# A change to a kernel

A Trainium2 kernel in Tile. Each change is traced through the code before it is run; then its result is given, and at the end why.

## The inputs

From the reference program:

~~~python
D_MODEL = 1024
BATCH = 1
SEQ = 2048
DEPTH = 2
N_A_LAYERS = DEPTH // 2
N_B_LAYERS = DEPTH - N_A_LAYERS
LRU_WIDTH = D_MODEL * 3 // 2
LRU_BLOCKS = 16
LRU_BLOCK_W = LRU_WIDTH // LRU_BLOCKS
CONV_WIDTH = 4
LRU_C = 8.0
N_Q_HEADS = 16
N_KV_HEADS = 2
GROUP = N_Q_HEADS // N_KV_HEADS
HEAD_DIM = 64
ATT_WIDTH = N_Q_HEADS * HEAD_DIM
WINDOW = 128
BLOCK = 128
EPS = 1e-6
kernel_name = "yoco_rglru_swa_sink_alibi_trunk"
_drawn_inputs = setup_inputs
def setup_inputs(seed: int = 0) -> dict:
    key = jax.random.key(seed)
    ks = jax.random.split(key, 20)
    nA, nB, R, D = N_A_LAYERS, N_B_LAYERS, LRU_WIDTH, D_MODEL
    f32 = jnp.float32
    nrm = lambda k, shape, s: jax.random.normal(k, shape, f32) * s
    x = jax.random.normal(ks[0], (BATCH, SEQ, D), f32)
    a_norm_g = 1.0 + nrm(ks[1], (nA, D), 0.02)
    a_w_in = nrm(ks[2], (nA, D, 2 * R), D ** -0.5)
    a_conv_w = nrm(ks[3], (nA, CONV_WIDTH, R), CONV_WIDTH ** -0.5)
    a_conv_b = nrm(ks[4], (nA, R), 0.01)
    a_gate_r_w = nrm(ks[5], (nA, LRU_BLOCKS, LRU_BLOCK_W, LRU_BLOCK_W), LRU_BLOCK_W ** -0.5)
    a_gate_r_b = nrm(ks[6], (nA, R), 0.01)
    a_gate_i_w = nrm(ks[7], (nA, LRU_BLOCKS, LRU_BLOCK_W, LRU_BLOCK_W), LRU_BLOCK_W ** -0.5)
    a_gate_i_b = nrm(ks[8], (nA, R), 0.01)
    a8 = jax.random.uniform(ks[9], (nA, R), f32, 0.9, 0.999)
    a0 = a8 ** (1.0 / LRU_C)
    a_lambda = jnp.log(a0) - jnp.log1p(-a0)
    a_w_out = nrm(ks[10], (nA, R, D), R ** -0.5)
    kv_norm_g = 1.0 + nrm(ks[11], (D,), 0.02)
    w_kv = nrm(ks[12], (D, 2 * N_KV_HEADS * HEAD_DIM), D ** -0.5)
    k_norm_g = 1.0 + nrm(ks[13], (HEAD_DIM,), 0.02)
    b_norm_g = 1.0 + nrm(ks[14], (nB, D), 0.02)
    b_w_in = nrm(ks[15], (nB, D, 2 * ATT_WIDTH), D ** -0.5)
    q_norm_g = 1.0 + nrm(ks[16], (nB, HEAD_DIM), 0.02)
    sinks = nrm(ks[17], (nB, N_Q_HEADS), 0.5)
    b_w_out = nrm(ks[18], (nB, ATT_WIDTH, D), ATT_WIDTH ** -0.5)
    return {"x": x, "a_norm_g": a_norm_g, "a_w_in": a_w_in, "a_conv_w": a_conv_w,
            "a_conv_b": a_conv_b, "a_gate_r_w": a_gate_r_w, "a_gate_r_b": a_gate_r_b,
            "a_gate_i_w": a_gate_i_w, "a_gate_i_b": a_gate_i_b, "a_lambda": a_lambda,
            "a_w_out": a_w_out, "kv_norm_g": kv_norm_g, "w_kv": w_kv, "k_norm_g": k_norm_g,
            "b_norm_g": b_norm_g, "b_w_in": b_w_in, "q_norm_g": q_norm_g, "sinks": sinks,
            "b_w_out": b_w_out}
def setup_inputs(seed=0):
    import zlib
    import numpy as np
    out = dict(_drawn_inputs(seed))
    spreads = {}
    factors = {'a_norm_g': 5.232,
     'a_gate_r_b': 8.0,
     'a_gate_i_b': 8.0,
     'kv_norm_g': 8.0,
     'k_norm_g': 8.0,
     'b_norm_g': 8.0,
     'q_norm_g': 8.0,
     'sinks': 64.0}
    for name, (base, spread) in spreads.items():
        noise = np.random.default_rng([zlib.crc32(name.encode()), seed]).standard_normal(out[name].shape)
        drawn = base * np.exp(spread * noise) if base else spread * noise
        out[name] = __import__('jax').numpy.asarray(drawn.astype(out[name].dtype))
    for name, factor in factors.items():
        out[name] = (out[name] * factor).astype(out[name].dtype)
    return out
~~~

## The kernel

This version passes the check below. Parts that the changes do not touch are left out, as marked.

~~~python
import itertools
import math
from contextlib import ExitStack
import numpy as np
import concourse.bass as bass
import concourse.tile as tile
from concourse import mybir
from concourse.masks import make_identity
from concourse._compat import with_exitstack
F32 = mybir.dt.float32
F16 = mybir.dt.float16
BF16 = mybir.dt.bfloat16
I32 = mybir.dt.int32
U32 = mybir.dt.uint32
AF = mybir.ActivationFunctionType
ALU = mybir.AluOpType
AX = mybir.AxisListType
P = 128
S = 2048
D = 1024
R = 1536
NB = S // P
KD = D // P
KR = R // P
CH = 512
NCH = S // CH
NTRI = 4
HEADS = 16
HD = 64
EPS = 1e-6
GCOLS = 480
NEG = -3.0e38
LEAD = 25852
PAIR, GAPS = 440, (1000, 800)
TIMES = ((3400, 2618, 5141, 853), (3000, 7453, 7241, 5986), (0, 3400, 8541, 853), (0, 853, 853, 7653))
RANK = (4, 4, 0, 1, 0, 5, 1, 5, 4, 1, 3, 3, 5, 1)
RATE = (3, 3, 3, 2)
LATE = (0, 0, 0, 300, -100, 200)
F2AHEAD = 200
LO_POOL = (1, 2)
AHEAD = (200, 200, 200)
X_RING = (0, 1, 4)
HL_RING = (2, 3, 5)
LN2_15 = 15.0 * math.log(2.0)
ACT_, DVE_, POOL_, SP_ = range(4)
WAKE = 60
class Flag:
    def __init__(self, plan):
        self.plan, self.t, self.queue = plan, None, []
    def set(self):
        self.t = self.plan.now
        for chain, rank in self.queue:
            self.plan.step(chain, rank, self.t)
class Plan:
    def __init__(self):
        self.now = 0.0
        self.free = [0.0] * 4
        self.port = [0.0] * 4
        self.table = None
        self.asks = []
        self.n = 0
    def go(self, chain, rank):
        self.step(chain, rank, self.now + WAKE)
    def step(self, chain, rank, t):
        now, self.now = self.now, t
        r = next(chain, None)
        while r is not None and not isinstance(r, Flag) and r[0] is None:
            self.n += 1
            self.asks.append((t + r[1], rank, self.n, chain, (None, 0)))
            self.now = now
            return
        if isinstance(r, Flag):
            if r.t is None:
                r.queue.append((chain, rank))
            else:
                self.n += 1
# ... lines 77 to 81 left out
    def begin(self, ask):
        t, rank, n, chain, r = ask
        e = r[0]
        if e is None:
            return t
        t = max(t, self.free[e])
        if len(r) > 2 and r[2]:
            t = max(t, self.port[DVE_ + POOL_ - e])
        if len(r) > 3 and self.table not in (None, r[3]):
            t += 1280
        return t
# ... lines 93 to 123 left out
        assert all(h is None for h in heads), "the plan is stuck"
@with_exitstack
def trunk(ctx, tc, x, wA, gw, par, gains, woA, wkv, wB, woB, vec, alib, out):
    nc = tc.nc
    act, dve, pool, pe = nc.scalar, nc.vector, nc.gpsimd, nc.tensor
    cp = ctx.enter_context(tc.tile_pool(name="cp", bufs=1))
    wp = ctx.enter_context(tc.tile_pool(name="wp", bufs=1))
    xk = ctx.enter_context(tc.tile_pool(name="xk", bufs=1))
    xpool = ExitStack()
    xp = xpool.enter_context(tc.tile_pool(name="xn", bufs=1))
    tmp = [xp]
    dr = ctx.enter_context(tc.tile_pool(name="dr", bufs=1, space=bass.MemoryType.DRAM))
    psA = ExitStack()
    tpb = [2]
    psum = [psA.enter_context(tc.tile_pool(name="psA", bufs=1, space=bass.MemoryType.PSUM))]
    id16 = xp.tile([P, P], F16, name="id16")
    make_identity(nc, id16)
    id32 = xp.tile([P, P], F32, name="id32")
    make_identity(nc, id32)
    ones = cp.tile([P, P], F32, name="ones")
    dve.memset(ones, 1.0)
    mhalf = cp.tile([P, HEADS], F32, name="mhalf")
    dve.memset(mhalf, -0.5)
    gain = xp.tile([P, 3 * KD], F32, name="gain")
    nc.scalar.dma_start(gain, gains)
    gabs = xp.tile([P, 3 * KD], F32, name="gabs")
    dve.scalar_tensor_tensor(gabs, gain, -1.0, gain, ALU.mult, ALU.max)
    pr = xp.tile([P, KR, 8], F32, name="pr")
    yD = dr.tile([NB, P, KR, P], F32, name="yD")
    x1D = dr.tile([NB, P, D], F32, name="x1D")
    def pst(shape, dt, tag, name, bufs):
        return psum[0].tile(shape, dt, tag=tag, name=name, bufs=bufs)
    cnt = [0]
    def uniq(s):
        cnt[0] += 1
        return f"{s}_{cnt[0]}"
    def f2_turn(mx, n):
        tp = pst([n, P], F32, "tp", uniq("f2t"), 2)
        pe.transpose(tp, mx, id32)
        return tp
    def f2_round(tp, n):
        m1 = xp.tile([n, 1], F32, tag="f2m", name=uniq("f2m"), bufs=2)
        dve.tensor_reduce(m1, tp, AX.X, ALU.max)
        m2 = xp.tile([n, 1], F32, tag="f2n", name=uniq("f2n"), bufs=2)
        dve.tensor_scalar(m2, m1, 1e-30, None, ALU.max)
        m3 = xp.tile([n, 1], F32, tag="f2o", name=uniq("f2o"), bufs=2)
        dve.tensor_scalar(m3.bitcast(U32), m2.bitcast(U32), 0x7F800000, None, ALU.bitwise_and)
        dg = xp.tile([n, n], F32, tag="f2d", name=uniq("f2d"), bufs=2)
        dve.tensor_scalar(dg, id32[:n, :n], m3, None, ALU.mult)
        return dg
    def f2_back(dg, n):
        bp = pst([P, n], F32, "tp", uniq("f2b"), 2)
        pe.matmul(bp, ones[:n, :], dg, start=True, stop=True)
        return bp
    def floor2(mx, n, keep):
        with tc.high_priority(offset=F2AHEAD):
            dve.tensor_copy(keep, f2_back(f2_round(f2_turn(mx, n), n), n))
    def floor2_apart(mx, n, keep, t1, t2):
        for _ in range(t1):
            yield 1
        with tc.issue_after(lastmm[0].ins):
            tp = f2_turn(mx, n)
        yield 1
        dg = f2_round(tp, n)
        for _ in range(t2):
            yield 1
        with tc.issue_after(lastmm[0].ins):
            bp = f2_back(dg, n)
        dve.tensor_copy(keep, bp)
    lastmm = [None]
    def col(name, n=1):
        return tmp[0].tile([P, n], F32, tag=f"{name}{n}", name=uniq(name), bufs=2)
    def mm(o, lhsT, rhs, start, stop):
        lastmm[0] = pe.matmul(o, lhsT, rhs, start=start, stop=stop, skip_group_check=True)
    cb2 = xp.tile([P, 2], F32, name="cb2")
    cneg = xp.tile([P, KR], F32, name="cneg")
    chalf = xp.tile([P, KR], F32, name="chalf")
    def conv_bounds():
        cabs = xp.tile([P, KR, 5], F32, name="cabs")
        dve.scalar_tensor_tensor(cabs, pr[:, :, 0:5], -1.0, pr[:, :, 0:5], ALU.mult, ALU.max)
        csum = xp.tile([P, KR], F32, name="csum")
        dve.tensor_reduce(csum, cabs[:, :, 0:4], AX.X, ALU.add)
        cmx = xp.tile([P, 2], F32, name="cmx")
        dve.tensor_reduce(cmx[:, 0:1], csum, AX.X, ALU.max)
        dve.tensor_reduce(cmx[:, 1:2], cabs[:, :, 4], AX.X, ALU.max)
        floor2(cmx, 2, cb2)
    def decay():
        nlam = xp.tile([P, KR], F32, name="nlam")
        lamv = pr[:, :, 7]
        dve.tensor_scalar(nlam, lamv, -1.0, None, ALU.mult)
        nal = xp.tile([P, KR], F32, name="nal")
        dve.tensor_tensor(nal, nlam, lamv, ALU.min)
        ee = xp.tile([P, KR], F32, name="ee")
        act.activation(ee, nal, AF.Exp)
        e2 = xp.tile([P, KR], F32, name="e2")
        dve.tensor_scalar(e2, ee, 2.0, None, ALU.add)
        e3 = xp.tile([P, KR], F32, name="e3")
        dve.reciprocal(e3, e2)
        sv = xp.tile([P, KR], F32, name="sv")
        dve.tensor_tensor(sv, ee, e3, ALU.mult)
        s2 = xp.tile([P, KR], F32, name="s2")
        dve.tensor_tensor(s2, sv, sv, ALU.mult)
        hn = xp.tile([P, KR], F32, name="hn")
# ... lines 227 to 231 left out
        sp = xp.tile([P, KR], F32, name="sp")
# ... lines 233 to 236 left out
    def wtile(name):
        return wp.tile([P, 2, 3072], F16, tag="W", name=name, bufs=4)
    def absmax_rows(src, nk, gcol, dest):
        a = col("amx", nk)
        dve.tensor_reduce(a, src, AX.X, ALU.max, apply_absolute_value=True)
        dve.tensor_tensor(a, a, gabs[:, gcol : gcol + nk], ALU.mult)
        dve.tensor_reduce(dest, a, AX.X, ALU.max)
    def row_scales(nk, gcol, inv):
        gs = col("gs", nk)
        dve.tensor_scalar(gs, gain[:, gcol : gcol + nk], inv, 16384.0, ALU.mult, ALU.mult)
        return gs
    def split_flat(src, scale, hi, lo):
        act.activation(hi, src, AF.Copy, scale=scale)
        dve.scalar_tensor_tensor(lo, src, scale, hi, ALU.mult, ALU.subtract)
    def rstd10(ss, eng):
        var = col("var")
        eng.tensor_scalar(var, ss, 1.0 / D, EPS, ALU.mult, ALU.add)
        rs = col("rs")
        pool.tensor_tensor(rs, var, mhalf[:, 0:1], ALU.pow)
        r10 = col("r10")
        eng.tensor_scalar(r10, rs, 1024.0, None, ALU.mult)
        return r10
    def normalize(xb, hi, lo, rs=pool):
        ss = col("ss")
        act.activation(lo.bitcast(BF16), xb, AF.Square, accum_out=ss)
        split_flat(xb, rstd10(ss, rs), hi, lo)
    def transpose_to(parts, dest):
        for w in range(2):
            tp = pst([P, KD, P], F16, "tp", uniq("xt"), tpb[0])
            for k in range(KD):
                pe.transpose(tp[:, k], parts[w][:, k * P : (k + 1) * P], id16)
            if w == 0:
                act.copy(dest[:, w], tp)
            else:
                dve.tensor_copy(dest[:, w], tp)
    def flip(src, dest):
        nc.sync.dma_start_transpose(dest, src)
    def run_side(side, n, late=0):
        with tc.high_priority(offset=-late):
            for _ in range(n):
                if next(side, None) is None:
                    return
    def drain(g):
        for _ in g or ():
            pass
    PASSES = ((0, 0), (0, 1), (1, 0))
    p1pool = ExitStack()
    p1 = p1pool.enter_context(tc.tile_pool(name="p1", bufs=1, side="right"))
    ymx = xp.tile([P, NCH, KR], F32, name="ymx")
    xnT = [(xk if c > 1 else xp).tile([P, 2 * KD * CH], F16, name=f"xnT{c}") for c in range(NCH)]
    xnV = [t.rearrange("p (w k n) -> p w k n", w=2, k=KD) for t in xnT]
    uhist = xp.tile([P, KR, 3], F32, name="uhist")
    hlast = xp.tile([P, KR], F32, name="hlast")
    def stx(name, shape, dt=F32):
        return p1.tile(shape, dt, tag="st", name=uniq(name), bufs=3)
    def load_x(c, b, dst):
        nc.sync.dma_start(dst, x[c * CH + b * P : c * CH + (b + 1) * P, :])
    def turn_x(c, b, parts):
        transpose_to(parts, xnV[c][:, :, :, b * P : (b + 1) * P])
    def xparts():
        return tuple(p1.tile([P, D], F16, tag=f"ri{w}", name=uniq("xri"), bufs=4) for w in range(2))
    def load_ring(p):
        if p < NB - 4:
            load_x(1 + p // 4, p % 4, xb0[X_RING[p % 3]])
    def norm_chunk(c):
        for b in range(CH // P):
            p = 4 * (c - 1) + b
            if p:
                load_ring(p + 2)
                yield 1
            t = xb0[HL_RING[p % 3]].bitcast(F16)
            normalize(xb0[X_RING[p % 3]], t[:, 0:D], t[:, D : 2 * D])
            flip(t, xnV[c].rearrange("p w k n -> p (w k) n")[:, :, b * P : (b + 1) * P])
            yield 1
    def load_part(g, part, h, t):
        c0 = part * R + g * 384
        nc.sync.dma_start(t, wA[:, c0 : c0 + 384].rearrange("(k p) c -> p k c", p=P)[:, 4 * h : 4 * h + 4])
    def part_loads(g, part):
        st = [stx("st", [P, 4, 384]) for _ in range(2)]
        for h in range(2):
            load_part(g, part, h, st[h])
        return st
    def part_max(st, m):
        mx = col("mx", 2)
        for h in range(2):
            absmax_rows(st[h], 4, 4 * h, mx[:, h : h + 1])
            yield 1
        dve.tensor_reduce(m, mx, AX.X, ALU.max)
    def split_part(part, W, st, pw):
        inv = col("inv")
        dve.reciprocal(inv, pw)
        gs = row_scales(KD, 0, inv)
        w = wtile(uniq("w")).rearrange("p a (k c) -> p a k c", k=KD)
        W["w%d" % part], W["p%d" % part] = w, pw
        for k in range(KD):
            split_flat(st[k // 4][:, k % 4], gs[:, k : k + 1], w[:, 0, k], w[:, 1, k])
            if k % 2:
                yield 1
    def gates_load(g):
        st = stx("gst", [P, 2 * GCOLS])
        nc.sync.dma_start(st, gw[g])
        return st
    def split_gates(W, st, pw):
        inv = col("inv")
        dve.reciprocal(inv, pw)
        sc = col("gsc")
        dve.tensor_scalar(sc, inv, 16384.0, None, ALU.mult)
        w = p1.tile([P, 2, 2, GCOLS], F16, tag="gw", name=uniq("gw"), bufs=2)
        for i in range(2):
            split_flat(st[:, i * GCOLS : (i + 1) * GCOLS], sc, w[:, 0, i], w[:, 1, i])
            yield 1
        W["gt"], W["pg"] = w, pw
    def scales_x(g, W):
# ... lines 350 to 362 left out
        cw = xp.tile([P, 3, 5], F32, tag="cwS", name=uniq("cwS"), bufs=2)
# ... lines 364 to 368 left out
    def scales_g(W):
        rsc = col("rsc")
        dve.tensor_scalar(rsc, W["pb"], W["pg"], 2.0**-28, ALU.mult, ALU.mult)
        gsc = col("gsc2")
        dve.tensor_scalar(gsc, W["p1"], 2.0**-24, None, ALU.mult)
        W["rsc"], W["gsc"] = rsc, gsc
    def prep(g, W):
# ... lines 376 to 395 left out
        scales_g(W)
    def proj(w, j, c, name):
        o = pst([P, CH], F32, "mm", name, 6)
        n = 0
        for wi, xi in PASSES:
            for k in range(KD):
                mm(o, w[:, wi, k, j * P : (j + 1) * P], xnV[c][:, xi, k, :], n == 0, n == 3 * KD - 1)
                n += 1
        return o
# ... lines 405 to 420 left out
    def unit(g, c, W):
        xs, hls, gss = [], [], []
        b3 = p1.tile([P, 2, CH], F16, tag="b3", name=uniq("b3"), bufs=2)
        def inx(j):
            t = 3 * g + j
            o = first[j] if first else proj(W["w0"], j, c, uniq("pu"))
            with tc.high_priority(offset=AHEAD[0]):
                u = p1.tile([P, CH + 3], F32, tag="u", name=uniq("u"), bufs=3)
# ... lines 429 to 435 left out
                xc = p1.tile([P, CH], F32, tag="xc", name=uniq("xc"), bufs=4)
# ... lines 437 to 440 left out
                hl = p1.tile([P, 2, CH], F16, tag="hl", name=uniq("hl"), bufs=4)
# ... lines 442 to 447 left out
        def ing(j):
            o = proj(W["w1"], j, c, uniq("pg"))
            with tc.high_priority(offset=AHEAD[1]):
                gs = p1.tile([P, CH], F32, tag="gs", name=uniq("gs"), bufs=4)
                act.activation(gs, o, AF.Silu, scale=W["gsc"])
            gss.append(gs)
        def gate(w):
# ... lines 455 to 464 left out
            for j in range(3):
                t = 3 * g + j
                v = p1.tile([P, CH], F32, tag=f"ri{w}", name=uniq("ri"), bufs=4)
# ... lines 468 to 471 left out
        def decayed(ra):
            qs = []
            for j in range(3):
                t = 3 * g + j
                q = p1.tile([P, CH], F32, tag="q", name=uniq("q"), bufs=3)
# ... lines 477 to 484 left out
        def recur(j, a, i, q):
            t = 3 * g + j
            dve.scalar_tensor_tensor(i, xs[j], W["isig"], i, ALU.mult, ALU.mult)
            dve.scalar_tensor_tensor(q, a, 1.0, q, ALU.add, ALU.mult)
            dve.tensor_tensor(i, i, q, ALU.mult)
            h = p1.tile([P, CH], F32, tag="h", name=uniq("h"), bufs=2)
            init = 0.0 if c == 0 else hlast[:, t : t + 1]
            dve.tensor_tensor_scan(h, a, i, init, ALU.mult, ALU.add)
            if c + 1 < NCH:
                pool.tensor_copy(hlast[:, t : t + 1], h[:, CH - 1 : CH])
            return h
        def emit_y(j, h):
            t = 3 * g + j
            gs = gss[j]
            dve.tensor_tensor(gs, h, gs, ALU.mult)
            dve.tensor_reduce(ymx[:, c, t : t + 1], gs, AX.X, ALU.max, apply_absolute_value=True)
            pool.dma_start(
                yD[4 * c : 4 * c + 4, :, t, :].rearrange("b p n -> p b n"),
                gs.rearrange("p (b n) -> p b n", n=P),
            )
# ... lines 505 to 546 left out
    def first_side():
        m = col("m", 2)
        yield from part_max(st0[2:4], m[:, 0:1])
        dve.tensor_reduce(m[:, 1:2], g0, AX.X, ALU.max, apply_absolute_value=True)
        pw = col("pw1", 2)
        floor2(m, 2, pw)
        yield from split_part(1, W0, st0[2:4], pw[:, 0:1])
        load_ring(2)
        yield from split_gates(W0, g0, pw[:, 1:2])
        decay()
        scales_g(W0)
    def ahead(loads, n):
        q, loads = [], list(loads)
        for _ in range(len(loads)):
            while len(q) <= n and loads:
                q.append(loads.pop(0)())
            yield q.pop(0)
    def wo_load(k):
        st = stx("wst", [P, D])
        nc.sync.dma_start(st, woA[k * P : (k + 1) * P, :])
        return st
    def wo_tiles():
        return ahead([lambda k=k: wo_load(k) for k in range(KR)], 2)
    def w_out_scale():
        omx = xp.tile([P, KR], F32, name="omx")
        tiles = wo_tiles()
# ... lines 573 to 582 left out
        iwo = xp.tile([P, 1], F32, name="iwo")
# ... lines 584 to 586 left out
    def w_out_prep(q):
        w = wtile(uniq("wo")).rearrange("p a (k c) -> p a k c", k=3)
        wo.append(w)
        for k in range(3):
            st = next(wos)
            yield 1
            split_flat(st, swo, w[:, 0, k], w[:, 1, k])
    def y_scales(c0, c1):
        n = c1 - c0
        ym = col("ym", n)
        dve.tensor_reduce(ym, ymx[:, c0:c1], AX.X, ALU.max)
        yield from floor2_apart(ym, n, py[:, c0:c1], 4, 6)
        iy = col("iy", n)
        dve.reciprocal(iy, py[:, c0:c1])
        dve.tensor_scalar(sy[:, c0:c1], iy, 16384.0, None, ALU.mult)
        if c1 == NCH:
            dve.tensor_scalar(cA[:, c0:c1], py[:, c0:c1], pwo, 2.0**-28, ALU.mult, ALU.mult)
    pwo = xp.tile([P, 1], F32, name="pwo")
    swo = xp.tile([P, 1], F32, name="swo")
    py, sy, cA = (xp.tile([P, NCH], F32, name=n) for n in ("py", "sy", "cA"))
    W = W0
    for g in range(NTRI):
# ... lines 609 to 633 left out
        W = Wn
# ... lines 635 to 637 left out
    bw = ctx.enter_context(tc.tile_pool(name="bw", bufs=1, side="right", reuse_waits="tile"))
    wq = [bw.tile([P, 2, 2, 2 * D], F16, name=f"wq{i}") for i in range(4)]
    wk = bw.tile([P, 2, KD, 256], F16, name="wk")
    vecs = bw.tile([P, 144], F32, name="vecs")
    xT = [bw.tile([P, 2 * KD, P], F16, name=f"xT{i}") for i in range(2)]
    nc.sync.dma_start(vecs, vec)
    pBs = bw.tile([P, 4], F32, name="pBs")
    pB = {k: pBs[:, i : i + 1] for i, k in enumerate(("kv", "q", "g", "o"))}
    swb = bw.tile([P, 1], F32, name="swb")
# ... lines 647 to 654 left out
        yh = [xnT[b % 2][:, h0 + i * KR * P : h0 + (i + 1) * KR * P] for i in range(2)]
# ... lines 656 to 675 left out
    def bstage():
        stg[0] += 1
        i = stg[0] % 4
        return xnT[3].bitcast(F32)[:, i * D : (i + 1) * D]
    def load_kv(i):
        st = bstage().rearrange("p (k c) -> p k c", k=4)
        nc.sync.dma_start(st, wkv.rearrange("(k p) c -> p k c", p=P)[:, 4 * i : 4 * i + 4])
        return st
    def load_row(w, k, c0):
        st = bstage()
        nc.sync.dma_start(st, w[k * P : (k + 1) * P, c0 : c0 + D])
        return st
# ... lines 688 to 690 left out
    def prep_B():
        mx = col("bmx", 2)
        m4 = col("m", 4)
        mq = xp.tile([P, 3, KD], F32, name="mq")
# ... lines 695 to 704 left out
        tiles = ahead(kv_loads + wB_loads, 3)
# ... lines 706 to 715 left out
        gsb = [xp.tile([P, KD], F32, name=f"gsb{h}") for h in range(2)]
# ... lines 717 to 731 left out
    ws = wspool.enter_context(tc.tile_pool(name="ws", bufs=1))
    def orow(wi, k):
        i = 2 * (k % 4) + wi
        return xnT[2 + k // 4][:, i * D : (i + 1) * D]
    def ws_load(k):
        st = ws.tile([P, D], F32, tag="ws", name=uniq("ws"), bufs=2)
        nc.sync.dma_start(st, woB[k * P : (k + 1) * P, :])
        return st
    def prep_out():
        for k, st in enumerate(ahead([lambda k=k: ws_load(k) for k in range(KD)], 1)):
            yield 1
            split_flat(st, swb, orow(0, k), orow(1, k))
            yield 1
    side = itertools.chain(y_scales(2, NCH), prep_B(), prep_out())
    for b in range(NB):
        for _ in out_block(b):
            run_side(side, 2 if b else 0, LATE[5])
        if b == NB - 3:
            drain(side)
            fx = ws.tile([P, D], F32, tag="ws", name="fx", bufs=2)
            nc.sync.dma_start(fx, x1D[0])
            fh = ws.tile([P, D], F32, tag="ws", name="fh", bufs=2).bitcast(F16)
            normalize(fx, fh[:, 0:D], fh[:, D : 2 * D])
            flip(fh, xT[0])
    wspool.close()
    xpool.close()
    psA.close()
    psum[0] = ctx.enter_context(tc.tile_pool(name="psB", bufs=1, space=bass.MemoryType.PSUM, reuse_waits="tile"))
    p3 = ctx.enter_context(tc.tile_pool(name="p3", bufs=1, reuse_waits="tile"))
    tmp[0] = p3
    wA_, wB_, wC_, ppx = (wtile(n).rearrange("p a b -> p (a b)") for n in ("sq", "qy", "gg", "ppx"))
    sS = wA_[:, 0 : 4 * D].bitcast(F32).rearrange("p (h n) -> p h n", h=HEADS)
    qnS = wA_[:, 4 * D : 6 * D].bitcast(F32).rearrange("p (h d) -> p h d", h=HEADS)
    qhS = wB_[:, 0 : 2 * D].rearrange("p (h r d) -> p h r d", h=HEADS, r=2)
    yS = wB_[:, 2 * D : 4 * D].bitcast(F32)
    yhl = wB_[:, 4 * D : 6 * D]
    dummy = p3.tile([P, 2 * 512], F16, name="dummy")
    pool.memset(dummy, 0.0)
    gsS = [wC_[:, 2 * i * D : 2 * (i + 1) * D].bitcast(F32) for i in range(2)]
    ph1 = p3.tile([P, 2 * D], F16, name="ph1")
    phS = [t.rearrange("p (w h n) -> p w h n", w=2, h=8) for t in (wC_[:, 4 * D : 6 * D], ph1)]
    xhl = ppx[:, 0 : 2 * D]
    pTs = [ppx[:, 2 * n * D : 2 * (n + 1) * D].rearrange("p (w h n) -> p w h n", w=2, h=8) for n in (1, 2)]
    gg = p3.tile([P, HD], F32, name="gg")
    dve.scalar_tensor_tensor(gg, vecs[:, 0:64], 0.125, vecs[:, 64:128], ALU.mult, ALU.mult)
    ggm = p3.tile([P, 1], F32, name="ggm")
    dve.tensor_reduce(ggm, gg, AX.X, ALU.max, apply_absolute_value=True)
    dve.tensor_scalar(ggm, ggm, 2.0**-20, None, ALU.max)
    pgg = p3.tile([P, 1], F32, name="pgg")
    dve.tensor_scalar(pgg.bitcast(U32), ggm.bitcast(U32), 0x7F800000, None, ALU.bitwise_and)
    igg = p3.tile([P, 1], F32, name="igg")
    dve.reciprocal(igg, pgg)
    gk = p3.tile([P, HD], F32, name="gk")
    dve.tensor_scalar(gk, gg, igg, 2048.0, ALU.mult, ALU.mult)
    qsc = p3.tile([P, HEADS], F32, name="qsc")
    ssc = p3.tile([P, HEADS], F32, name="ssc")
    for h in range(0, HEADS, 2):
        pool.memset(qsc[:, h : h + 2], 2.0 ** (4 + h // 2))
        pool.memset(ssc[:, h : h + 2], 2.0 ** -(15 + h // 2))
    dve.tensor_scalar(ssc, ssc, pgg, None, ALU.mult)
    iss = p3.tile([P, 1], F32, name="iss")
    dve.tensor_scalar(iss, igg, 2.0**15, None, ALU.mult)
    al = p3.tile([P, 2 * P], F32, name="al")
    nc.sync.dma_start(al, alib)
    dve.tensor_scalar(al, al, iss, None, ALU.mult)
    negt = p3.tile([P, P], F32, name="negt")
    pool.affine_select(negt, ones, [[1, P]], ALU.is_gt, 0.0, base=0, channel_multiplier=-1)
    mask = p3.tile([P, P], I32, name="mask")
    dve.tensor_copy(mask, negt)
    dve.tensor_scalar(negt, negt, NEG, None, ALU.mult)
    def eps_of(key, name):
        i = p3.tile([P, 1], F32, name=name + "i")
        dve.reciprocal(i, pB[key])
        e = p3.tile([P, 1], F32, name=name)
        dve.tensor_scalar(i, i, 2.0**24, None, ALU.mult)
        dve.tensor_tensor(e, i, i, ALU.mult)
        dve.tensor_scalar(e, e, EPS, None, ALU.mult)
        return e
    epsk = eps_of("kv", "epsk")
    epsq = eps_of("q", "epsq")
    gscB = p3.tile([P, 1], F32, name="gscB")
    dve.tensor_scalar(gscB, pB["g"], 2.0**-24, None, ALU.mult)
    cB = p3.tile([P, 1], F32, name="cB")
    dve.tensor_scalar(cB, pB["o"], pB["kv"], 2.0**-31, ALU.mult, ALU.mult)
    st = [dict() for _ in range(NB)]
    bsf = lambda n: slice(8 * n, 8 * n + 8)
    flag = lambda: Flag(plan)
    plan = Plan()
    F = {k: [flag() for _ in range(NB)] for k in ("x1", "xT", "kT", "vt", "qT", "gs", "yT", "yfree", "q", "proj", "out")}
    H = {k: [flag() for _ in range(2 * NB)] for k in ("s", "cut", "pT", "pU", "sums", "gsr", "pv")}
    ring = {"mm": [], "s": [], "po": []}
    def slot(kind, bufs):
        r = ring[kind]
        return [r[-bufs]] if len(r) >= bufs else []
    def taken(kind):
        ring[kind].append(flag())
        return ring[kind][-1]
    def proj3(o, xt, w, n0, n1, nk=KD):
        d = 4 * (n1 - n0) / 2.4
        i = 0
        for xi, wi in PASSES:
            for k in range(nk):
                if i and i % 4 == 0:
                    yield [], d
                mm(o[0], xt[:, xi * nk + k, :], w(wi, k)[:, n0:n1], i == 0, i == 3 * nk - 1)
                i += 1
    def product(need, shape, xt, w, n0, n1, nk, then):
        yield need + slot("mm", 3), 4 * (n1 - n0) / 2.4
        o = [pst(shape, F32, "mm", uniq("pm"), 3)]
        free = taken("mm")
        yield from proj3(o, xt, w, n0, n1, nk)
        then(o[0], free)
    def qrow(wi, k):
        return wq[k // 2][:, wi, k % 2, :]
    def kvrow(wi, k):
        return wk[:, wi, k, :]
    def project(b):
        xt = xT[b % 2]
        yield from product([F["xT"][b]], [P, 256], xt, kvrow, 0, 256, KD, lambda o, f: plan.go(kv_chain(b, o, f), RANK[3]))
        st[b]["qparts"] = [flag() for _ in range(2)]
        for n in range(2):
            yield from product(
                [], [P, CH], xt, qrow, n * CH, n * CH + CH, KD, lambda o, f, n=n: plan.go(q_part(b, n, o, f), RANK[4])
            )
        plan.go(q_chain(b), RANK[5])
    def project_gate(b):
        xt = xT[b % 2]
        st[b]["gs"] = gsS[b % 2]
        st[b]["gparts"] = [flag() for _ in range(2)]
        for n in range(2):
            yield from product(
                [],
                [P, CH],
                xt,
                qrow,
                D + n * CH,
                D + n * CH + CH,
                KD,
                lambda o, f, n=n: plan.go(g_part(b, n, o, f), RANK[6]),
            )
        F["proj"][b].set()
    def finish(b):
        d = st[b]
        parts = d["parts"]
        nk = KD // parts
        for p in range(parts):
            for n in range(2):
                yt = d["yTt"][:, 2 * p * nk : 2 * (p + 1) * nk]
                yield from product(
                    [],
                    [P, CH],
                    yt,
                    lambda wi, k: orow(wi, p * nk + k),
                    n * CH,
                    n * CH + CH,
                    nk,
                    lambda o, f, n=n, p=p: plan.go(x_add(b, n, p, o, f), RANK[7]),
                )
            if p + 1 < parts:
                yield [d["yTp"]], 0
        F["out"][b].set()
    def scores(b, n):
        d = st[b]
        yield [F["qT"][b], F["kT"][b]], 0
        if n == 0:
            for k in ("rl", "lsum", "mr", "mt", "bi", "sk"):
                d[k] = col(k, HEADS)
            d["parts"] = 2 if b == NB - 1 else 1
        qT, kt = d["qT"], d["kT"]
        left = [4]
        for hp in range(4 * n, 4 * n + 4):
            yield slot("s", 3), PAIR
            o = pst([P, 2, 2 * P], F32, "s", uniq("s"), 3)
            free = taken("s")
            for i in range(2):
                h = 2 * hp + i
                for w in range(2):
                    mm(o[:, i], qT[:, h], kt[:, h // 8, w].rearrange("p r n -> p (r n)"), w == 0, w == 1)
            plan.go(evacuate(b, n, hp, o, free, left), RANK[0])
            yield GAPS[0]
        H["s"][2 * b + n].set()
    def values(b, n):
        d = st[b]
        i = 2 * b + n
        yield [F["vt"][b], H["pT"][i]], 0
        plan.go(scale_gate(b, n), RANK[1])
        vt = d["vt"]
        for q4 in range(2):
            for k, p in enumerate((pTs[n], phS[n])):
                yield (slot("po", 2) if k == 0 else [H["pU"][i]]), 300
                if k == 0:
                    o = pst([P, 4, 2, HD], F32, "po", uniq("po"), 2)
                    free = taken("po")
                for w in range(2):
                    for j in range(4):
                        h = 4 * q4 + j
                        of = o[:, j, 0] if w else o[:, j].rearrange("p a d -> p (a d)")
                        v = vt[:, k, n, 0] if w else vt[:, k, n].rearrange("p a d -> p (a d)")
                        mm(of, p[:, w, h], v, k + w + j == 0, k == 1 and w == 1)
            plan.go(y_part(b, n, q4, o, free), RANK[2])
            if q4 == 0:
                yield GAPS[1]
        H["pv"][i].set()
    def attention():
        for b in range(NB):
            g = TIMES[min(b, 1) if b < NB - 2 else b - NB + 4]
            yield from scores(b, 0)
            yield g[0]
            if b:
                yield from values(b - 1, 1)
            yield g[1]
            yield from scores(b, 1)
            yield g[2]
            yield from values(b, 0)
            yield g[3]
        yield from values(NB - 1, 1)
    def others():
        yield from project(0)
        yield from project_gate(0)
        for b in range(NB):
            if b + 1 < NB:
                yield from project(b + 1)
                yield from project_gate(b + 1)
            if b:
                yield [F["yT"][b - 1]], 0
                yield from finish(b - 1)
        yield [F["yT"][NB - 1]], 0
        yield from finish(NB - 1)
    def products():
        debt = 0.0
        fill = others()
        head = next(fill)
        for item in itertools.chain([LEAD], attention(), [1e9]):
            if isinstance(item, tuple):
                yield item
                continue
            debt += item
            while debt > 0 and head is not None:
                yield head
                debt -= head[1]
                head = next(fill, None)
    def fetch_chain(b):
        if b >= 4:
            yield st[b - 4]["stored"]
        yield SP_, 300
        xb = p3.tile([P, D], F32, tag="x1", name=uniq("x1"), bufs=4)
        nc.sync.dma_start(xb, x1D[b])
        st[b]["x1"] = xb
        yield None, 3300
        F["x1"][b].set()
    def norm_chain():
        for b in range(1, NB):
            yield F["x1"][b]
            xb = st[b]["x1"]
            hi, lo = xhl[:, 0:D], xhl[:, D : 2 * D]
            yield ACT_, 1250
# ... lines 988 to 993 left out
            rs = col("rs")
            pool.tensor_tensor(rs, var, mhalf[:, 0:1], ALU.pow)
            yield DVE_, 160, 1
            r10 = col("r10")
# ... lines 998 to 1008 left out
    def kv_chain(b, kv, free):
        d = st[b]
        yield ACT_, 650
        kn = p3.tile([P, 2, HD], F32, tag="kn", name=uniq("kn"), bufs=1)
# ... lines 1013 to 1016 left out
        kva = col("kva", 2)
        dve.tensor_scalar(kva, kss, 1.0 / HD, epsk, ALU.mult, ALU.add)
        yield POOL_, 720
        rk = col("rk", 2)
        pool.tensor_tensor(rk, kva, mhalf[:, 0:2], ALU.pow)
        yield DVE_, 500
        for h in range(2):
            dve.scalar_tensor_tensor(kn[:, h], kv[:, h * 64 : h * 64 + 64], rk[:, h : h + 1], gk, ALU.mult, ALU.mult)
        yield ACT_, 270
        v32 = p3.tile([P, 2, HD], F32, tag="v32", name=uniq("v32"), bufs=2)
        act.activation(v32, kv[:, 128:256].rearrange("p (h d) -> p h d", h=2), AF.Copy, scale=2.0**-21)
        d["v32"] = v32
        free.set()
        plan.go(v_chain(b), RANK[10])
        yield ACT_, 500
        kd = p3.tile([P, 2, 2, 2, HD], F16, tag="kd", name=uniq("kd"), bufs=1)
# ... lines 1033 to 1035 left out
        for r in range(2):
            pool.tensor_tensor(kd[:, :, 1, r], kn, kd[:, :, 0, 0], ALU.subtract)
        if b >= 2:
            yield H["s"][2 * b - 3]
        yield SP_, 1200
        kt = p3.tile([P, 2, 2, 2, P], F16, tag="kT", name=uniq("kT"), bufs=2)
        flip(kd.rearrange("p h w r d -> p (h w r d)"), kt.rearrange("p h w r n -> p (h w) r n")[:, :, 1, :])
        d["kT"] = kt
        yield None, 1700
        yield POOL_, 620, 1
        if b == 0:
            pool.memset(kt[:, :, :, 0, :], 0.0)
        else:
            pool.tensor_copy(kt[:, :, :, 0, :], st[b - 1]["kT"][:, :, :, 1, :])
        F["kT"][b].set()
    def v_chain(b):
        d = st[b]
        v32 = d["v32"]
        if b >= 3:
            yield H["pv"][2 * b - 5]
        yield ACT_, 280
        vt = p3.tile([P, 2, 2, 2, HD], F16, tag="vt", name=uniq("vt"), bufs=3)
        act.copy(vt[:, 0, :, 0], v32)
        yield POOL_, 880, 1
        vd = p3.tile([P, 2, HD], F32, tag="vd", name=uniq("vd"), bufs=1)
        pool.tensor_tensor(vt[:, 0, :, 1], v32, vt[:, 0, :, 0], ALU.subtract)
        if b == 0:
            pool.tensor_scalar(vd, v32, -1.0, None, ALU.mult)
        else:
            pool.tensor_tensor(vd, st[b - 1]["v32"], v32, ALU.subtract)
        yield ACT_, 290
        act.copy(vt[:, 1, :, 0], vd)
        yield POOL_, 430, 1
        pool.tensor_tensor(vt[:, 1, :, 1], vd, vt[:, 1, :, 0], ALU.subtract)
        d["vt"] = vt
        F["vt"][b].set()
    def q_part(b, n, o, free):
        if b:
            yield F["q"][b - 1]
        sq = qhS.rearrange("p h r d -> p (h r d)").bitcast(F32)
        sl = qnS[:, 8 * n : 8 * n + 8].rearrange("p h d -> p (h d)")
        yield ACT_, 1170
        act.activation(sq[:, n * CH : n * CH + CH], o, AF.Square)
        act.copy(sl, o)
        free.set()
        st[b]["qparts"][n].set()
    def q_chain(b):
        d = st[b]
# ... lines 1084 to 1088 left out
        qss = col("qss", HEADS)
        dve.tensor_reduce(qss, sq.rearrange("p (h d) -> p h d", d=HD), AX.X, ALU.add)
        yield DVE_, 230, 1
        qva = col("qva", HEADS)
        dve.tensor_scalar(qva, qss, 1.0 / HD, epsq, ALU.mult, ALU.add)
        yield POOL_, 2920
        rq = col("rq", HEADS)
        pool.tensor_tensor(rq, qva, mhalf, ALU.pow)
        yield POOL_, 220, 1
        rq2 = col("rq2", HEADS)
        pool.tensor_tensor(rq2, rq, qsc, ALU.mult)
        yield POOL_, 1900, 1
        pool.tensor_tensor(qn, qn, rq2.unsqueeze(2).to_broadcast([P, HEADS, HD]), ALU.mult)
        yield ACT_, 1050
        act.copy(qh[:, :, 0], qn)
# ... lines 1104 to 1108 left out
        qT = p3.tile([P, HEADS, P], F16, tag="qT", name=uniq("qT"), bufs=1)
        flip(qh.rearrange("p h r d -> p (h r d)"), qT)
        F["q"][b].set()
        d["qT"] = qT
        yield None, 2900
        F["qT"][b].set()
    def g_part(b, n, o, free):
        if b >= 2:
            yield F["yfree"][b - 2]
        yield ACT_, 690, 0, "silu"
        act.activation(st[b]["gs"][:, n * CH : n * CH + CH], o, AF.Silu, scale=gscB)
        free.set()
        st[b]["gparts"][n].set()
    def evacuate(b, n, hp, o, free, left):
        s, d = sS, st[b]
        sl = s[:, 2 * hp : 2 * hp + 2]
        if b and hp % 4 == 0:
            yield H["cut"][2 * b + n - 2]
        yield ACT_, 350
        act.copy(sl, o[:, :, P:])
        yield DVE_, 440
        dve.copy_predicated(sl, mask.unsqueeze(1).to_broadcast([P, 2, P]), o[:, :, 0:P])
        free.set()
        if b == 0:
            yield DVE_, 330, 1
            dve.tensor_tensor(sl, sl, negt.unsqueeze(1).to_broadcast([P, 2, P]), ALU.add)
        yield DVE_, 440, 1
        for i in range(2):
            h = 2 * hp + i
            m = d["mr"][:, h : h + 1]
            dve.tensor_tensor_reduce(s[:, h], s[:, h], al[:, i * P : (i + 1) * P], 1.0, -3.4e38, ALU.add, ALU.max, m)
        left[0] -= 1
        if left[0] == 0:
            plan.go(softmax(b, n), RANK[11])
    def softmax(b, n):
        s, d = sS, st[b]
# ... lines 1145 to 1151 left out
        for h in range(8 * n, 8 * n + 8):
# ... lines 1153 to 1160 left out
            )
        plan.go(row_sums(b, n), RANK[12])
        ph, pT = phS[n], pTs[n]
        if b:
            yield H["pv"][i - 2]
        yield DVE_, 700, 1
        dve.tensor_copy(ph[:, 0], s[:, hs])
        yield DVE_, 1220, 1
        dve.tensor_tensor(ph[:, 1], s[:, hs], ph[:, 0], ALU.subtract)
        H["cut"][i].set()
        yield SP_, 1900
        flip(ph.rearrange("p w h n -> p (w h n)"), pT.rearrange("p w h n -> p (w h) n"))
        yield None, 2500
        H["pT"][i].set()
        for w in range(2):
            yield POOL_, 1090, 1
            pool.affine_select(ph[:, w], pT[:, w], [[0, 8], [-1, P]], ALU.is_gt, 0.0, base=0, channel_multiplier=1)
        H["pU"][i].set()
    def row_sums(b, n):
        d = st[b]
# ... lines 1181 to 1189 left out
        dve.reciprocal(rl, lsum)
        H["sums"][i].set()
    def scale_gate(b, n):
        d = st[b]
        hs = bsf(n)
        yield H["sums"][2 * b + n]
        yield d["gparts"][n]
        gv = d["gs"].rearrange("p (h d) -> p h d", d=HD)
        yield POOL_, 1050, 1
        pool.tensor_tensor(gv[:, hs], gv[:, hs], d["rl"][:, hs].unsqueeze(2).to_broadcast([P, 8, HD]), ALU.mult)
        H["gsr"][2 * b + n].set()
    def y_part(b, n, q4, o, free):
        if b and n == 0 and q4 == 0:
            yield F["yfree"][b - 1]
        c0 = n * CH + q4 * 256
        yv = yS[:, c0 : c0 + 256].rearrange("p (h d) -> p h d", d=HD)
        yield ACT_, 370
        act.copy(yv, o[:, :, 1])
        yield DVE_, 420
        dve.tensor_tensor(yv, yv, o[:, :, 0], ALU.add)
        free.set()
        if q4 == 1 and (n == 1 or st[b]["parts"] == 2):
            plan.go(gate_chain(b, n if st[b]["parts"] == 2 else 0), RANK[13])
    def gate_chain(b, i):
        d = st[b]
        parts = d["parts"]
        n = D // parts
        y, gs = yS, d["gs"]
        yield H["gsr"][2 * b + (i if parts == 2 else 0)]
        yield H["gsr"][2 * b + (i if parts == 2 else 1)]
        yi = y[:, i * n : (i + 1) * n]
        yield DVE_, 1225 / parts, 1
        dve.tensor_tensor(yi, yi, gs[:, i * n : (i + 1) * n], ALU.mult)
        yield DVE_, 1220 / parts
        ya = col("ya")
# ... lines 1225 to 1227 left out
        pyb = col("pyb")
        dve.tensor_scalar(pyb.bitcast(U32), ya.bitcast(U32), 0x7F800000, None, ALU.bitwise_and)
        iyb = col("iyb")
        dve.reciprocal(iyb, pyb)
        syb = col("syb")
        dve.tensor_scalar(syb, iyb, 16384.0, None, ALU.mult)
        co = col("co")
        dve.tensor_tensor(co, pyb, cB, ALU.mult)
        d.setdefault("co", []).append(co)
        yh = yhl[:, 2 * i * n : 2 * (i + 1) * n]
        yield ACT_, 1150 / parts
        act.activation(yh[:, 0:n], yi, AF.Copy, scale=syb)
        yield DVE_, 1285 / parts, 1
        dve.scalar_tensor_tensor(yh[:, n : 2 * n], yi, syb, yh[:, 0:n], ALU.mult, ALU.subtract)
        if i == parts - 1:
            F["yfree"][b].set()
        if b and i == 0:
            yield F["out"][b - 1]
        yield SP_, 1900
        if i == 0:
            d["yTt"] = p3.tile([P, 2 * KD, P], F16, tag="yT", name=uniq("yT"), bufs=1)
            d["yTp"] = flag()
        m = 2 * KD // parts
        flip(yh, d["yTt"][:, i * m : (i + 1) * m])
        yield None, 2700
        (F["yT"][b] if i == 0 else d["yTp"]).set()
    def x_add(b, n, p, o, free):
        d = st[b]
        sl = d["x1"][:, n * CH : n * CH + CH]
        yield DVE_, 740
        dve.scalar_tensor_tensor(sl, o, d["co"][p], sl, ALU.mult, ALU.add)
        free.set()
        if d["parts"] == 2:
            if p == 1:
                yield SP_, 300
                nc.sync.dma_start(out[b * P : (b + 1) * P, n * CH : n * CH + CH], sl)
        elif n == 1:
            yield POOL_, 640
            pool.dma_start(out[b * P : (b + 1) * P, :], d["x1"])
            yield None, 3300
            d["stored"].set()
    for b in range(NB):
        st[b]["stored"] = flag()
    F["xT"][0].set()
    first = len(nc.cur_bb.bb.instructions)
    for b in range(NB):
        plan.go(fetch_chain(b), RANK[8])
    plan.go(norm_chain(), RANK[9])
    plan.run([products()])
    last = {}
    for ins in list(nc.cur_bb.bb.instructions)[first:]:
        if ins.engine in last:
            dep = mybir.DependencyInfo(mybir.DependencyClass.NoSync, mybir.DependencyReason.DATA)
            tc.add_manual_dep(ins, last[ins.engine], dep, reason="plan")
        last[ins.engine] = ins.name
_OUTS = [((S, D), "float32")]
def _layout(inputs):
# ... lines 1285 to 1287 left out
    for g in range(NTRI):
        for i, w in enumerate((wr, wi)):
            b = w[4 * g : 4 * g + 4]
            o = gw[g, :, i]
# ... lines 1292 to 1329 left out
def kernel(**inputs):
# ... lines 1331 to 1334 left out
    for name, a in _layout(inputs).items():
        a = np.ascontiguousarray(a)
        arrays[f"in_{name}_dram"] = a
        args.append(
            nc.dram_tensor(f"in_{name}_dram", a.shape, mybir.dt.from_np(a.dtype), kind="ExternalInput").ap()
        )
    for i, (shape, dtype) in enumerate(_OUTS):
        dt = mybir.dt.from_np(np.dtype(dtype))
        args.append(nc.dram_tensor(f"out_{i}_dram", shape, dt, kind="ExternalOutput").ap())
# ... lines 1344 to 1348 left out
~~~

## The check

Each version is built for the chip and then run in the instruction-level simulator with its race detector on. The run must end, and the outputs must be finite and agree with the reference within bounds. A version can fail by a data race, a semaphore race, a deadlock, NaN or inf, wrong values, a read of memory that it has not written, or a refusal by the build. The simulator fills memory that was never written with NaN and refuses most reads of bytes that still belong to an earlier tile. Tile gives a tile its slot at its first write; tiles of one tag take their slots in the order in which the code first writes them, while other ready work may be reordered; a deadlock over slots is found when the kernel is built.

## Change 1, to the kernel above

~~~diff
--- before.py
+++ after.py
@@ -30,10 +30,11 @@
 EPS = 1e-6
 GCOLS = 480
 NEG = -3.0e38
-LEAD = 25852
-PAIR, GAPS = 440, (1000, 800)
-TIMES = ((3400, 2618, 5141, 853), (3000, 7453, 7241, 5986), (0, 3400, 8541, 853), (0, 853, 853, 7653))
-RANK = (4, 4, 0, 1, 0, 5, 1, 5, 4, 1, 3, 3, 5, 1)
+LEAD = 28405
+PAIR, GAPS = 440, (1200, 0)
+TIMES = ((853, 8541, 0, 0), (3000, 8306, 8935, 3439), (0, 5953, 4253, 0), (0, 0, 0, 4247))
+LATER = (2, 0, 1)
+RANK = (4, 5, 2, 0, 3, 4, 0, 1, 5, 2, 5, 4, 5, 1)
 RATE = (3, 3, 3, 2)
 LATE = (0, 0, 0, 300, -100, 200)
 F2AHEAD = 200
@@ -765,8 +766,6 @@
     qhS = wB_[:, 0 : 2 * D].rearrange("p (h r d) -> p h r d", h=HEADS, r=2)
     yS = wB_[:, 2 * D : 4 * D].bitcast(F32)
     yhl = wB_[:, 4 * D : 6 * D]
-    dummy = p3.tile([P, 2 * 512], F16, name="dummy")
-    pool.memset(dummy, 0.0)
     gsS = [wC_[:, 2 * i * D : 2 * (i + 1) * D].bitcast(F32) for i in range(2)]
     ph1 = p3.tile([P, 2 * D], F16, name="ph1")
     phS = [t.rearrange("p (w h n) -> p w h n", w=2, h=8) for t in (wC_[:, 4 * D : 6 * D], ph1)]
@@ -817,7 +816,7 @@
     bsf = lambda n: slice(8 * n, 8 * n + 8)
     flag = lambda: Flag(plan)
     plan = Plan()
-    F = {k: [flag() for _ in range(NB)] for k in ("x1", "xT", "kT", "vt", "qT", "gs", "yT", "yfree", "q", "proj", "out")}
+    F = {k: [flag() for _ in range(NB)] for k in ("x1", "xT", "kT", "vt", "qT", "gs", "yT", "yfree", "yh", "q", "proj", "out")}
     H = {k: [flag() for _ in range(2 * NB)] for k in ("s", "cut", "pT", "pU", "sums", "gsr", "pv")}
     ring = {"mm": [], "s": [], "po": []}
     def slot(kind, bufs):
@@ -935,28 +934,27 @@
     def attention():
         for b in range(NB):
             g = TIMES[min(b, 1) if b < NB - 2 else b - NB + 4]
-            yield from scores(b, 0)
-            yield g[0]
+            steps = [scores(b, 0), scores(b, 1), values(b, 0)]
             if b:
-                yield from values(b - 1, 1)
-            yield g[1]
-            yield from scores(b, 1)
-            yield g[2]
-            yield from values(b, 0)
-            yield g[3]
+                steps.insert(1 if b < NB - 1 else 2, values(b - 1, 1))
+            for step, more in zip(steps, g):
+                yield from step
+                yield more
         yield from values(NB - 1, 1)
     def others():
-        yield from project(0)
-        yield from project_gate(0)
+        seq = [("project", 0), ("gate", 0)]
         for b in range(NB):
             if b + 1 < NB:
-                yield from project(b + 1)
-                yield from project_gate(b + 1)
+                seq += [("project", b + 1), ("gate", b + 1)]
             if b:
-                yield [F["yT"][b - 1]], 0
-                yield from finish(b - 1)
-        yield [F["yT"][NB - 1]], 0
-        yield from finish(NB - 1)
+                seq.append(("finish", b - 1))
+        for i, late in reversed(list(enumerate(LATER))):
+            j = seq.index(("finish", NB - 1 - len(LATER) + i))
+            seq.insert(j + late, seq.pop(j))
+        for kind, b in seq + [("finish", NB - 1)]:
+            if kind == "finish":
+                yield [F["yT"][b]], 0
+            yield from {"project": project, "gate": project_gate, "finish": finish}[kind](b)
     def products():
         debt = 0.0
         fill = others()
@@ -1051,10 +1049,10 @@
     def v_chain(b):
         d = st[b]
         v32 = d["v32"]
-        if b >= 3:
-            yield H["pv"][2 * b - 5]
+        if b >= 2:
+            yield H["pv"][2 * b - 3]
         yield ACT_, 280
-        vt = p3.tile([P, 2, 2, 2, HD], F16, tag="vt", name=uniq("vt"), bufs=3)
+        vt = p3.tile([P, 2, 2, 2, HD], F16, tag="vt", name=uniq("vt"), bufs=2)
         act.copy(vt[:, 0, :, 0], v32)
         yield POOL_, 880, 1
         vd = p3.tile([P, 2, HD], F32, tag="vd", name=uniq("vd"), bufs=1)
@@ -1122,7 +1120,7 @@
     def evacuate(b, n, hp, o, free, left):
         s, d = sS, st[b]
         sl = s[:, 2 * hp : 2 * hp + 2]
-        if b and hp % 4 == 0:
+        if b:
             yield H["cut"][2 * b + n - 2]
         yield ACT_, 350
         act.copy(sl, o[:, :, P:])
@@ -1199,7 +1197,7 @@
         pool.tensor_tensor(gv[:, hs], gv[:, hs], d["rl"][:, hs].unsqueeze(2).to_broadcast([P, 8, HD]), ALU.mult)
         H["gsr"][2 * b + n].set()
     def y_part(b, n, q4, o, free):
-        if b and n == 0 and q4 == 0:
+        if b and n == 0:
             yield F["yfree"][b - 1]
         c0 = n * CH + q4 * 256
         yv = yS[:, c0 : c0 + 256].rearrange("p (h d) -> p h d", d=HD)
@@ -1231,23 +1229,26 @@
         dve.reciprocal(iyb, pyb)
         syb = col("syb")
         dve.tensor_scalar(syb, iyb, 16384.0, None, ALU.mult)
-        co = col("co")
+        co = p3.tile([P, 1], F32, tag="co", name=uniq("co"), bufs=4)
         dve.tensor_tensor(co, pyb, cB, ALU.mult)
         d.setdefault("co", []).append(co)
         yh = yhl[:, 2 * i * n : 2 * (i + 1) * n]
+        if b and i == 0:
+            yield F["yh"][b - 1]
         yield ACT_, 1150 / parts
         act.activation(yh[:, 0:n], yi, AF.Copy, scale=syb)
         yield DVE_, 1285 / parts, 1
         dve.scalar_tensor_tensor(yh[:, n : 2 * n], yi, syb, yh[:, 0:n], ALU.mult, ALU.subtract)
         if i == parts - 1:
             F["yfree"][b].set()
-        if b and i == 0:
-            yield F["out"][b - 1]
+        if b >= 2 and i == 0:
+            yield F["out"][b - 2]
         yield SP_, 1900
         if i == 0:
-            d["yTt"] = p3.tile([P, 2 * KD, P], F16, tag="yT", name=uniq("yT"), bufs=1)
+            d["yTt"] = p3.tile([P, 2 * KD, P], F16, tag="yT", name=uniq("yT"), bufs=2)
             d["yTp"] = flag()
         m = 2 * KD // parts
+        F["yh"][b].set()
         flip(yh, d["yTt"][:, i * m : (i + 1) * m])
         yield None, 2700
         (F["yT"][b] if i == 0 else d["yTp"]).set()
~~~

### Trace

1. The hunks in order.
 - Constants: `LEAD`, `GAPS`, `TIMES`, `RANK` change; `LATER` is new.
 - The `dummy` tile (2048 B) and its `pool.memset` go.
 - `F` gains `"yh"`.
 - `attention` builds a step list; the last block's `values(14, 1)` moves behind both its `scores`. `others` builds `seq` and moves some finishes.
 - `vt` goes from 3 to 2 buffers, waiting on `H["pv"][2 * b - 3]`.
 - `evacuate` waits on `cut` for every `hp`; `y_part` waits on `yfree` for both `q4`.
 - `co` gets its own tag with 4 buffers, the `yhl` write waits on `F["yh"][b - 1]`, `yT` gets 2 buffers with a wait on `out[b - 2]`.

2. `dummy`: no printed line reads it. The Pool memset carried no flag, so no wait disappears with it.

3. Space. yT adds 4096 B, vt saves 1024, dummy saves 2048, co adds about 64: net about +1088 B. Sum per partition at p3:
 - ones + mhalf 576; W 4 x 12288 = 49152; xnT2 and xnT3 32768.
 - bw: wq 65536, wk 8192, vecs 576, xT 8192, pBs and swb 64 = 82560. Fixed part: 165056.
 - p3: ph1 4096, gg + gk 512, ten small 320, qsc + ssc 128, al 1024, negt + mask 1024 = 7104; x1 16384; kn 512, v32 1024, kd 1024, kT 4096, vt 2048, vd 512 = 9216; qT 4096; yT 8192; sixteen-wide columns about 1280, small columns about 704, co 128. That is about 47104.
 - Total about 212160. The Trainium skill's SBUF page gives about 208 KiB usable, 212992 B. It fits by about 800 B. Columns in the omitted parts of softmax, row_sums and q_chain could take some of that; this remains a small risk.

4. PSUM: "mm" 3, "s" 3 and "po" 2 are each one bank: 8, unchanged.

5. `seq` by hand. Plain tail: P14 G14 F12 P15 G15 F13 F14. F14, late 1: popped from the end and inserted past the end, same place. F13, late 0: same place. F12, late 2: popped at j, inserted after P15 G15. Result: P14 G14 P15 G15 F12 F13 F14, then F15. No entry is lost.

6. Can the PE order put a finish before the values it needs? Fill costs: project 2560 + 10240, gate 10240, finish 10240, hence 33280 per block. Attention debt for a middle block: 8 x 1200 + 0 + 23680 = 33280, so the two stay in step. Block 0 runs from 28405 to 28405 + 9600 + 9394 = 47399. P1 ends at 35840, before scores(1, 0). F0 starts at 69120; values(0, 1) comes at 47399 + 7800 = 55199. Each middle block shifts both by 33280, so F(b-1) keeps about 14000 of room.

7. The tail. Block 14 starts at 480039, values(13, 1) at 484839, block 15 at 499845 (9600 + 10206 later). P15 ends at 481280, so scores(15, 0) has its input. F12 spans 491520-501760, F13 501760-512000, and F14 starts at 512000. values(14, 1) comes at 509445, ahead of F14. values(15, 1) follows cumulative 513692, so the wait on `F["yT"][14]` has already been passed. No cycle appears.

8. Gate and mm slots at the tail. `g_part(15)` waits on `yfree[13]`, which needs values(13, 1) at 484839. The first product needing G15's first slot back is the second of F12, near 496640. The values are already issued, so the slot returns.

9. vt with two buffers. vt(b) takes the slot of vt(b-2), last read by values(b-2, 1) since `values` uses only `d["vt"]` of its own block. Index 2(b-2)+1 = 2b-3 is exactly the flag waited on. b = 2 waits pv[1], b = 15 waits pv[27]. values(b-2, 1) runs in block b-1, before values(b, 0), so the wait can be met.

10. Does the later v_chain harm v32, also two buffers? v32(b) reuses v32(b-2), whose last reader is v_chain(b-1), now behind values(b-3, 1). For b = 3 that is at 55199, while P3 starts at 79360. For b = 15: values(12, 1) at 454559, P15 at 468480. About 14000 remain for a chain of about 2000. `vd` keeps its order because successive chains wait on successive values.

11. yT. Slot of b-2, readers finish(b-2), and `F["out"]` is set after those matmuls are emitted. For b = 14 that is out[12] at 501760, before F14 needs yT[14]. For b = 15 it is out[13], whose finish reads nothing of block 15. `d["yTt"]` is created by part 0; part 1 follows values(15, 1), after F13, so the name exists.

12. yhl. Could `F["yh"][b].set()` before `flip` let the next write be emitted first? `Flag.set` steps the waiter, whose next line is `yield ACT_, 1150 / parts`, only an ask; the flip is emitted before the activation body. For b = 15 part 1 has no `yh` wait, yet step 7 shows flip 14 already emitted. The second set of `yh[15]` has no queued waiter.

13. yS upper half: y_part(b, 1) has no yfree wait. Its po slot is two back, belonging to y_part(b, 0), which frees only after yfree[b-1]. Lower half: both `q4` chains now wait, queued in order, so `q4 == 1` still launches the gate last.

14. co with four buffers. co(15, part 1) is number 16 and reuses co(12). Its reader x_add(12) must be emitted earlier: F14's first product needs the "mm" slot three back, F12's last, which x_add frees; that product precedes values(15, 1). Earlier blocks have a full block more. syb and pyb keep two buffers: chain b+1 starts after yfree[b], past chain b's last read.

15. evacuate: cut(b-1, n) comes from a softmax waiting on pv(b-2, n). For block 15, cut[29] needs pv[27], values(13, 1), ahead of scores(14, 1). softmax(15, 1) waits pv[29], issued after both scores; values(15, 0) needs only pv[28]. The moved order is satisfiable.

16. rl of block 15 reuses block 13's, last read by scale_gate(13, 1) in block 14.

17. RANK reorders only chains between flags. x_add n = 0 and n = 1 share a rank and are asked in order, so the full-row store follows both.

18. Weighing: no fault is certain. The riskiest new access is the two-buffer `vt` write, closed by `yield H["pv"][2 * b - 3]`. What remains is the tight space sum and unprinted lines. The forecast is a pass.

Verdict before the run: it passes the check (chance of passing: 85 in 100).

### Result

The version passed the check. It also gave the right result on a Trainium2 chip.

## Why change 1 passed

A near version deadlocked:

~~~text
DeadlockException: Deadlock detected!
Tile co_1767_14644 (needed by I-14645, InstTensorTensor from kernel.py::1233) is waiting for a slot of tag 'co1' of pool 'p3' (bufs=2); all of that tag's slots are held by co_1748_14457, co_1758_14561.
If the tiles on a line above must be live at the same time, raise bufs= for their tag or give some of them another tag.
  line 1342, in kernel: with tile.TileContext(nc) as tc:
~~~

From that version to this one:

~~~diff
--- before.py
+++ after.py
@@ -31,9 +31,9 @@
 GCOLS = 480
 NEG = -3.0e38
-LEAD = 29258
-PAIR, GAPS = 440, (1000, 800)
-TIMES = ((0, 8541, 0, 0), (3000, 8306, 8935, 3439), (0, 0, 853, 3400), (0, 0, 8518, 3400))
-LATER = (1, 0, 2)
-RANK = (4, 5, 2, 1, 4, 4, 0, 5, 2, 2, 5, 4, 5, 4)
+LEAD = 28405
+PAIR, GAPS = 440, (1200, 0)
+TIMES = ((853, 8541, 0, 0), (3000, 8306, 8935, 3439), (0, 5953, 4253, 0), (0, 0, 0, 4247))
+LATER = (2, 0, 1)
+RANK = (4, 5, 2, 0, 3, 4, 0, 1, 5, 2, 5, 4, 5, 1)
 RATE = (3, 3, 3, 2)
 LATE = (0, 0, 0, 300, -100, 200)
@@ -817,5 +817,5 @@
     flag = lambda: Flag(plan)
     plan = Plan()
-    F = {k: [flag() for _ in range(NB)] for k in ("x1", "xT", "kT", "vt", "qT", "gs", "yT", "yfree", "q", "proj", "out")}
+    F = {k: [flag() for _ in range(NB)] for k in ("x1", "xT", "kT", "vt", "qT", "gs", "yT", "yfree", "yh", "q", "proj", "out")}
     H = {k: [flag() for _ in range(2 * NB)] for k in ("s", "cut", "pT", "pU", "sums", "gsr", "pv")}
     ring = {"mm": [], "s": [], "po": []}
@@ -1121,5 +1121,5 @@
         s, d = sS, st[b]
         sl = s[:, 2 * hp : 2 * hp + 2]
-        if b and hp % 4 == 0:
+        if b:
             yield H["cut"][2 * b + n - 2]
         yield ACT_, 350
@@ -1198,5 +1198,5 @@
         H["gsr"][2 * b + n].set()
     def y_part(b, n, q4, o, free):
-        if b and n == 0 and q4 == 0:
+        if b and n == 0:
             yield F["yfree"][b - 1]
         c0 = n * CH + q4 * 256
@@ -1230,8 +1230,10 @@
         syb = col("syb")
         dve.tensor_scalar(syb, iyb, 16384.0, None, ALU.mult)
-        co = col("co")
+        co = p3.tile([P, 1], F32, tag="co", name=uniq("co"), bufs=4)
         dve.tensor_tensor(co, pyb, cB, ALU.mult)
         d.setdefault("co", []).append(co)
         yh = yhl[:, 2 * i * n : 2 * (i + 1) * n]
+        if b and i == 0:
+            yield F["yh"][b - 1]
         yield ACT_, 1150 / parts
         act.activation(yh[:, 0:n], yi, AF.Copy, scale=syb)
@@ -1247,4 +1249,5 @@
             d["yTp"] = flag()
         m = 2 * KD // parts
+        F["yh"][b].set()
         flip(yh, d["yTt"][:, i * m : (i + 1) * m])
         yield None, 2700
~~~

The most exposed place is the small `co` tile. `gate_chain` writes it on DVE, and the `x_add` chains read it only after the block's finish products.

In the near version `col("co")` gave two slots, and the message says `co_1767_14644` waited while `co_1748_14457` and `co_1758_14561` held both. The waiting instruction is an `InstTensorTensor`, the kind of the `co` write. The name counters are only 10 and 9 apart, while a middle block names many more tiles. So the three are likely block 14's and block 15's two parts. The plan fixes program order on each engine, so a third write placed ahead of the first tile's `x_add` can never get a slot. That slot rule comes from the message.

The new constants alone do not rule this out. F14 covers 512000 to 522240 in the debt count, while `values(15, 1)` starts at 513692, so block 15's second `co` can still precede the last `x_add` of block 14. What holds is `co = p3.tile([P, 1], F32, tag="co", name=uniq("co"), bufs=4)`: there are 17 tiles, and the last reuses block 12's slot, whose finish ends at 501760. F14's first product takes the "mm" slot three back, F12's last, which `x_add` frees only after its read.

Two slots with the new constants: not run. In the first kernel no printed flag covers this reuse; its timing protected it.

The trace in hindsight. The forecast was right. Step 14 decided it: number 16, counted from zero, reuses `co(12)`, and F14's first product stands behind that reader. It argued four slots suffice without showing that two would fail. Its counts hold on recount; one safety argument, in step 16, does not.

Step 3's 212160 B of about 208 KiB leaves only some hundreds of bytes; the build's success settles that it fits. Step 16 treats only `rl`; P15's distance from block 14's scores would not protect `qT`. In the debt count P15 started 584 ahead of block 14 before the change (478720 against 479304), and now starts 11559 ahead (468480 against 480039). For a one-buffer `qT` that those scores still read, a longer lead is less room. The order must come from a wait in the left-out `q_chain` lines, which the trace could not show; the pass settles this build only. The doubts over `yhl`, `yS` and `vt` in steps 9, 12 and 13 were closed from flags and printed order. The reported chip run gave the right result, which is separate evidence from the simulator's pass.

To carry over. When a planned per-engine order lets finishes run later or gives their input another buffer, count every small tile the finish still reads, such as `co`, through the last block where one block makes two. Place each reuse against the emission of its old reader.
